# A change to a kernel

A Trainium2 kernel in raw Bass. Each change is traced through the code before it is run; then its result is given, and at the end why.

## The inputs

From the reference program:

~~~python
D_MODEL = 1024
BATCH = 1
SEQ = 512
DEPTH = 2
N_MIXERS = 2
N_A_LAYERS = (DEPTH + 1) // 2
N_B_LAYERS = DEPTH // 2
CONV_KERNEL = 31
POOL_WINDOWS = (2, 4, 8, 16)
N_POOL_GROUPS = len(POOL_WINDOWS)
POOL_GROUP_DIM = D_MODEL // N_POOL_GROUPS
D_FF = ((8 * D_MODEL // 3 + 127) // 128) * 128
FFN_CONV_KERNEL = 3
RMS_EPS = 1e-6
LN_EPS = 1e-5
kernel_name = "hybrid_conformerconv_msnpool_convffn"
_drawn_inputs = setup_inputs
def setup_inputs(seed: int = 0) -> dict:
    key = jax.random.key(seed)
    ks = jax.random.split(key, 24)
    f32 = jnp.float32
    D, G, Cg = D_MODEL, N_POOL_GROUPS, POOL_GROUP_DIM
    nrm = lambda k, shape, sc: jax.random.normal(k, shape, f32) * sc
    gain = lambda k, shape: 1.0 + 0.05 * jax.random.normal(k, shape, f32)
    return {
        "x": jax.random.normal(ks[0], (BATCH, SEQ, D), f32),
        "norm_mix": gain(ks[1], (DEPTH, D)),
        "norm_ffn": gain(ks[2], (DEPTH, D)),
        "conv_w_pw1": nrm(ks[3], (N_A_LAYERS, D, 2 * D), D ** -0.5),
        "conv_b_pw1": nrm(ks[4], (N_A_LAYERS, 2 * D), 0.02),
        "conv_w_dw": nrm(ks[5], (N_A_LAYERS, CONV_KERNEL, D), CONV_KERNEL ** -0.5),
        "conv_b_dw": nrm(ks[6], (N_A_LAYERS, D), 0.02),
        "conv_ln_g": gain(ks[7], (N_A_LAYERS, D)),
        "conv_ln_b": nrm(ks[8], (N_A_LAYERS, D), 0.02),
        "conv_w_pw2": nrm(ks[9], (N_A_LAYERS, D, D), D ** -0.5),
        "conv_b_pw2": nrm(ks[10], (N_A_LAYERS, D), 0.02),
        "pool_w": nrm(ks[11], (N_B_LAYERS, G, Cg, Cg), Cg ** -0.5),
        "pool_b": nrm(ks[12], (N_B_LAYERS, D), 0.02),
        "pool_scale": gain(ks[13], (N_B_LAYERS, D)),
        "ffn_w_up": nrm(ks[14], (DEPTH, D, 2 * D_FF), D ** -0.5),
        "ffn_w_dw": nrm(ks[15], (DEPTH, FFN_CONV_KERNEL, D_FF), FFN_CONV_KERNEL ** -0.5),
        "ffn_b_dw": nrm(ks[16], (DEPTH, D_FF), 0.02),
        "ffn_w_down": nrm(ks[17], (DEPTH, D_FF, D), D_FF ** -0.5),
        "final_norm": gain(ks[18], (D,)),
    }
def setup_inputs(seed=0):
    import zlib
    import numpy as np
    out = dict(_drawn_inputs(seed))
    spreads = {}
    factors = {'conv_b_pw1': 4.253,
     'conv_ln_b': 5.035,
     'conv_b_pw2': 3.193,
     'pool_b': 4.289,
     'ffn_b_dw': 4.644}
    for name, (base, spread) in spreads.items():
        noise = np.random.default_rng([zlib.crc32(name.encode()), seed]).standard_normal(out[name].shape)
        drawn = base * np.exp(spread * noise) if base else spread * noise
        out[name] = __import__('jax').numpy.asarray(drawn.astype(out[name].dtype))
    for name, factor in factors.items():
        out[name] = (out[name] * factor).astype(out[name].dtype)
    return out
~~~

## The kernel

This version passes the check below. Parts that the changes do not touch are left out, as marked.

~~~python
import concourse.bass as bass
from concourse import mybir
from contextlib import ExitStack
P = 128
D = 1024
T = 512
FF = 2816
KD = D // P
KF = FF // P
UNIT = 8 * 2 * P
PART = UNIT // 4
PARTS = 4
# ... lines 13 to 18 left out
GROUP = D // len(WINDOWS)
BLOCKS = T // P
HT = T // 2
BAND = 3 * P
START = 16
BAND_COLS = len(WINDOWS) * (BAND + START)
RMS_EPS = 1e-6
LN_EPS = 1e-5
DEPTH = 2
PW1_STEPS = 4
# ... lines 29 to 35 stand in the diff
EARLY = 6
LATE = KF - EARLY
LATE_GROUPS = {6: 4, 10: 8, 14: 12}
END_GROUPS = {18: 2, 20: 4}
END = 4
ORDER = (1, 5, 6, 3, 7, 2, 4)
PRODUCTS = len(ORDER)
PLACE = {product: n for n, product in enumerate(ORDER)}
RING = 4
MIXED = {5: 0, 6: 1, 7: 2, 4: 3}
ACT_TILES, GATE_TILES = 0, 1
TURNS = ((1, ACT_TILES), (1, GATE_TILES), (5, ACT_TILES), (5, GATE_TILES), (6, ACT_TILES), (6, GATE_TILES), (3, ACT_TILES), (3, GATE_TILES),
         (7, ACT_TILES), (7, GATE_TILES), (2, ACT_TILES), (4, ACT_TILES), (2, GATE_TILES), (4, GATE_TILES))
ADDED = {5: 1, 6: 2, 3: 3, 7: 4}
FIRST, FIFTH, SECOND, LOW = 1, 2, 3, 4
# ... lines 51 to 53 left out
M_UP = [M_PW2 + PW2_STEPS, 0]
M_DOWN = [M_UP[0] + PLAIN, 0]
M_POOL = M_DOWN[0] + DOWN_STEPS
M_UP[1] = M_POOL + 1
M_DOWN[1] = M_UP[1] + PLAIN
DRAINED_PW1, DRAINED_UP = 0, (PW1_STEPS, PW1_STEPS + PLAIN)
# ... lines 60 to 99 left out
def build(nc, x_in, vecs, ident_in, band_in, w_pw1, w_pw2, w_up, w_down, w_pool, out):
    f32, f32r = mybir.dt.float32, mybir.dt.float32r
    ALU, ACT = mybir.AluOpType, mybir.ActivationFunctionType
    MUL, ADD, SUB = ALU.mult, ALU.add, ALU.subtract
    ctx = ExitStack()
    with ctx:
# ... lines 106 to 130 left out
        u_hi = place("u_hi", [P, EARLY, T], f32r)
        U_LO = at[0]
        u_lo = place("u_lo", [P, KF, T], f32r)
        u_sum = place("u_sum", [P, KF, T], f32, U_LO)
        SIDE_AT = at[0]
        late_hi = place("late_hi", [P, LATE, T], f32r)
        H_HI = at[0]
# ... lines 138 to 142 left out
        RING_AT = at[0]
# ... lines 144 to 147 left out
        pair_hi = [place(f"pair_hi{n}", [P, 2, KH, P], f32r, RING_AT + 8192 * n) for n in range(RING)]
        pair_lo = [place(f"pair_lo{n}", [P, 2, KH, P], f32r, RING_AT + 8192 * n + 4096) for n in range(RING)]
        pair_sum = [place(f"pair_sum{n}", [P, 2, KH, P], f32, RING_AT + 8192 * n + 4096) for n in range(RING)]
        raw_both = place("raw_both", [P, 2, 2, KH, 2, P], f32, W_RAW)
        raw_corner = [place(f"raw_corner{n}", [P, 2, KH, P], f32, H_HI + 8192 + 4096 * n) for n in range(2)]
# ... lines 153 to 210 left out
        bank = [ctx.enter_context(nc.psum_tensor(f"bank{b}", [P, T], f32)) for b in range(8)]
# ... lines 212 to 221 left out
        unit_done = sems("unit_done")
        drained = sems("drained", 4)
# ... lines 224 to 245 left out
        silu_done, act_scaled = sems("silu_done"), sems("act_scaled")
        u_rounded, u_split = sems("u_rounded"), sems("u_split")
        near_loaded, far_loaded, corner_loaded = sem("near_loaded"), sem("far_loaded"), sems("corner_loaded")
        weights_added, pair_rounded, pair_split, pair_done, act_done = sem("weights_added"), sem("pair_rounded"), sem("pair_split"), sem("pair_done"), sem("act_done")
# ... lines 250 to 252 left out
        h_scaled, mixed_added, mixed_rounded, mixed_split = sem("h_scaled"), sem("mixed_added"), sem("mixed_rounded"), sem("mixed_split")
        as_is_rounded, as_is_split = sem("as_is_rounded"), sem("as_is_split")
# ... lines 255 to 267 left out
        def as_f32(ap):
            return ap.bitcast(f32)
# ... lines 270 to 281 left out
        def job(layer, i, n):
            return step_of(layer, i) * PRODUCTS + n
# ... lines 284 to 299 left out
        def corner_here(queue, layer, i):
            here = [n for n in range(PLAIN, UP_STEPS) if n % 2 == i % 2]
            queue.wait_ge(corner_loaded[i % 2], 32 * (len(here) * layer + here.index(i) + 1))
# ... lines 303 to 306 left out
        def _(sp):
            def load_x(n, first, last):
                sp.dma_start(x_res[:, first:last, :], x_in[:, first:last, :]).then_inc(x_loaded[n], 16)
            def load_part(n):
                at_part = slice(n * PART, (n + 1) * PART)
                sp.dma_start(w_raw[0][:, at_part], w_pw1[1][:, at_part]).then_inc(part_loaded[n] if n < PARTS - 1 else raw_loaded[0], 16)
            sp.dma_start(par[:, 0:N_FIRST], vecs[:, 0:N_FIRST]).then_inc(par_loaded, 16)
# ... lines 314 to 322 left out
            def load_step(source, first, m, columns):
                for s in range(2):
                    sp.wait_ge(w_split[s], m)
                    sp.dma_start(w_raw[s][:, 0:columns], source[first + s]).then_inc(raw_loaded[s], 16)
            sp.dma_start(w_raw[1][:, :], w_pw1[0]).then_inc(raw_loaded[1], 16)
            sp.dma_start(par[:, N_FIRST:N_COLS], vecs[:, N_FIRST:N_COLS]).then_inc(taps_loaded, 16)
            sp.dma_start(ident[:, :], ident_in).then_inc(ident_loaded, 16)
            with sp.Fori(1, PW1_STEPS) as i:
                for s in range(2):
                    sp.wait_ge(w_split[s], M_PW1 + i)
                    sp.dma_start(w_raw[s][:, :], w_pw1[2 * i + 1 - s]).then_inc(raw_loaded[s], 16)
            load_step(w_pw2, 0, M_PW2, UNIT)
            for n in range(len(CONV_TILES)):
                for q in ((0, 1, 2, 3), (0, 1), (0, 1), ())[n]:
                    sp.wait_ge(even_drained, (0, QUADS, QUADS + STAGED)[n] + q + 1)
                    gather(sp, n, q)
            load_step(w_pw2, 2, M_PW2 + 1, UNIT)
            for layer in range(DEPTH):
                if layer == 1:
                    for t in range(2):
                        sp.wait_ge(gate_used[t], FAST)
                    sp.dma_start(band_raw[:, :], band_in).then_inc(band_loaded, 16)
                    load_step(w_pool, 0, M_POOL, POOL_UNIT)
                for i in range(PLAIN):
                    load_step(w_up, 2 * i + 2 * UP_STEPS * layer, M_UP[layer] + i, UNIT)
                for i in range(PLAIN, UP_STEPS):
                    step = step_of(layer, i)
# ... lines 350 to 361 stand in the diff
                        sp.wait_ge(weights_added, 4 * step)
# ... lines 363 to 368 stand in the diff
                        sp.dma_start(raw_both[:, s, 1, :, 0, :], blocks[1, 0][:, s, :, :]).then_inc(far_loaded, 16)
                sp.wait_ge(weights_added, 4 * FAST * (layer + 1))
                sp.wait_ge(pair_split, job(layer, UP_STEPS - 1, PLACE[2]) + 1)
                for s in range(2):
                    sp.dma_start(w_raw[s][:, 0:DOWN_UNIT], w_down[s + 2 * DOWN_STEPS * layer]).then_inc(raw_loaded[s], 16)
                with sp.Fori(1, DOWN_STEPS) as e:
                    load_step(w_down, 2 * e + 2 * DOWN_STEPS * layer, M_DOWN[layer] + e, DOWN_UNIT)
            for h in range(2):
                for c in range(0, KD, 1 + h):
                    sp.wait_ge(out_ready, KD // 2 * h + c // 2 + 1)
                    sp.dma_start(out[:, c, h * HT:(h + 1) * HT], out_sb[:, c, h * HT:(h + 1) * HT]).then_inc(out_stored, 16)
            sp.wait_ge(out_stored, 16 * 2 * KD)
        @block.gpsimd
        def _(pool):
            def split_late(layer, c):
                pool.wait_ge(late_rounded, LATE * layer + c + 1)
                nc.gpsimd.tensor_tensor(u_lo[:, EARLY + c, :], u_sum[:, EARLY + c, :], as_f32(late_hi[:, c, :]), SUB).then_inc(late_split, 1)
# ... lines 386 to 402 left out
            def split(s, m):
                pool.wait_ge(w_rounded[s], m + 1)
                nc.gpsimd.tensor_tensor(w_lo[s][:, :], w_raw[s][:, :], as_f32(w_hi[s][:, :]), SUB).then_inc(w_split[s], 1)
            def split_even(n):
                pool.wait_ge(even_rounded, n + 1)
                nc.gpsimd.tensor_tensor(even_lo[:, n, :, :], by_phase(glu_even[:, n % 2, :]), as_f32(even_hi[:, n, :, :]), SUB).then_inc(even_split, 1)
            def build_lo(n):
                nc.gpsimd.tensor_tensor(block_lo[:, n * ENTRIES:(n + 1) * ENTRIES, :], quad_mask[:, :].unsqueeze(1).broadcast_to([P, ENTRIES, QUAD]),
                                        as_f32(tap_lo[:, n, :]).unsqueeze(2).broadcast_to([P, ENTRIES, QUAD]), MUL).then_inc(lo_built, 1)
# ... lines 412 to 484 left out
        def _(act):
# ... lines 486 to 601 left out
            nc.scalar.activation(near_r[:, :], bank[BANK_MEAN][:, :], ACT.Copy).then_inc(near_copied, 1)
# ... lines 603 to 622 left out
            nc.scalar.activation(delta_tok[:, :], bank[BANK_DEV][:, 0:T:P], ACT.Copy, scale=1.0 / D).then_inc(delta_copied, 1)
# ... lines 624 to 627 left out
            def swish(c, tokens, n):
# ... lines 629 to 631 left out
                nc.scalar.activation(v_hi[:, c, tokens], conv_out[:, c, tokens], ACT.Copy).then_inc(v_rounded, 1)
# ... lines 633 to 636 left out
            def pw2_step(j, next_m):
                for s in range(2):
                    for t in range(2):
                        c = 4 * j + 2 * s + t
                        act.wait_ge(x_updated, X_PW2 + c + 1)
                        round_x(c, "ffn0", S_PW2 + c, t, f_hi)
                    round_unit(s, next_m, UNIT)
            for j in range(PW2_STEPS):
                pw2_step(j, M_PW2 + j + 1)
            def conv_middle(layer, i, t):
# ... lines 647 to 652 stand in the diff
                m, f = M_UP[layer], DRAINED_UP[layer]
                if 0 < i < PLAIN - 1:
                    round_unit(0, m + i + 1, UNIT)
                for t in range(2):
                    act.wait_ge(drained[t], f + i + 1)
                    conv_middle(layer, i, t)
                if i == PLAIN - 1:
                    round_pair(layer, PLAIN, 1)
                for t in range(2):
                    silu(layer, i, t)
                if i == 1:
                    round_as_is(layer, 1)
                    round_mixed(layer, 5)
                    round_mixed(layer, 6)
                if i == PLAIN - 1:
                    round_pair(layer, PLAIN, 5)
# ... lines 669 to 683 stand in the diff
                nc.scalar.activation(mixed[n][:, 0, :, :], mixed_whole[n][:, :, :], ACT.Copy).then_inc(mixed_rounded, 1)
            def round_as_is(layer, n):
                act.wait_ge(h_scaled, KD * layer + KH * (n + 1))
                if n == 0:
                    nc.scalar.activation(as_is[0][:, 0, 0, :, :], as_is_whole[0][:, 0, 1, :, :], ACT.Copy).then_inc(as_is_rounded, 1)
                else:
                    nc.scalar.activation(as_is[1][:, :, 0, :, :], as_is_whole[1][:, :, 1, :, :], ACT.Copy).then_inc(as_is_rounded, 1)
            def round_pair(layer, i, product):
                n, step = PLACE[product], step_of(layer, i)
                slot = slot_of(i, n)
                slot_free(act, layer, i, n)
                if product == 1:
                    act.wait_ge(near_loaded, 32 * (step + 1))
                    source = raw_pair(0, 0)
                elif product == 2:
                    act.wait_ge(far_loaded, 32 * (step + 1))
                    source = raw_pair(1, 0)
                elif product == 4:
                    corner_here(act, layer, i)
                    source = raw_corner[i % 2][:, :, :, :]
                else:
                    act.wait_ge(weights_added, 4 * step + ADDED[product])
                    source = pair_sum[slot][:, :, :, :]
                nc.scalar.activation(pair_hi[slot][:, :, :, :], source, ACT.Copy).then_inc(pair_rounded, 1)
            def copy_gate(layer, i, which):
                step, product = step_of(layer, i), {FIRST: 1, FIFTH: 5, SECOND: 6}[which]
                edge, low = gate_bank(i, 0), gate_bank(i, 1)
                act.wait_ge(pair_done, job(layer, i, PLACE[product]) + 1)
                if which == FIRST:
                    if step:
                        act.wait_ge(gate_added, 2 * step)
                    if i == PLAIN:
                        for t in range(2):
                            act.wait_ge(act_scaled[t], PLAIN * (layer + 1))
                if which == FIFTH:
                    dst, src = gate_fifth, edge[:, HT:T]
                else:
                    dst, src = gate_first_two[:, 0:HT] if which == FIRST else gate_first_two[:, HT:T], low[:, 0:HT]
                nc.scalar.activation(dst, src, ACT.Copy).then_inc(gate_copied, 1)
            def copy_first(layer, i):
                act.wait_ge(act_done, job(layer, i, PLACE[1]) + 1)
                if step_of(layer, i):
                    act.wait_ge(edge_added, step_of(layer, i))
                nc.scalar.activation(first_two[:, 0:HT], bank[BANK_LOW][:, 0:HT], ACT.Copy).then_inc(bank_copied, 1)
            def copy_fifth(layer, i):
                act.wait_ge(act_done, job(layer, i, PLACE[5]) + 1)
                if step_of(layer, i):
                    act.wait_ge(corner_added, step_of(layer, i))
                nc.scalar.activation(fifth, bank[BANK_EDGE][:, HT:T], ACT.Copy).then_inc(bank_copied, 1)
            def copy_second(layer, i):
                act.wait_ge(act_done, job(layer, i, PLACE[6]) + 1)
                nc.scalar.activation(first_two[:, HT:T], bank[BANK_LOW][:, 0:HT], ACT.Copy).then_inc(bank_copied, 1)
            def copy_low(layer, i):
                act.wait_ge(act_done, job(layer, i, PLACE[4]) + 1)
                act.wait_ge(conv3_done[1], UP_STEPS * layer + i)
                nc.scalar.activation(act_in[:, 1, 2:2 + HT], bank[BANK_LOW][:, 0:HT], ACT.Copy).then_inc(bank_copied, 1)
            def round_late(layer, c):
                act.wait_ge(pair_done, job(layer, UP_STEPS - 1, PLACE[(5, 6, 7, 4)[c // 4]]) + 1)
                if EARLY + c < 2 * PLAIN:
                    act.wait_ge(drained[2 + c % 2], DRAINED_UP[layer] + PLAIN)
                else:
                    act.wait_ge(gate_used[c % 2], step_of(layer, (EARLY + c) // 2) + 1)
                nc.scalar.activation(late_hi[:, c, :], u_sum[:, EARLY + c, :], ACT.Copy).then_inc(late_rounded, 1)
            def round_down(layer):
                act.wait_ge(raw_loaded[0], 16 * (M_DOWN[layer] + 1))
                act.wait_ge(pair_done, job(layer, UP_STEPS - 1, PLACE[1]) + 1)
                nc.scalar.activation(down_hi[:, :], w_raw[0][:, 0:DOWN_UNIT], ACT.Copy).then_inc(w_rounded[0], 1)
            def fast_step(layer, i):
                last, step = i == UP_STEPS - 1, step_of(layer, i)
                copy_first(layer, i)
                round_pair(layer, i, 3)
                copy_gate(layer, i, FIRST)
                if i > PLAIN:
                    silu(layer, i - 1, 1)
                copy_fifth(layer, i)
                round_pair(layer, i, 7)
# ... lines 760 to 765 stand in the diff
                copy_gate(layer, i, SECOND)
                round_pair(layer, i, 4)
                if last:
                    for c in range(4, 8):
                        round_late(layer, c)
                    round_down(layer)
                else:
# ... lines 773 to 786 left out
                else:
                    act.wait_ge(pair_done, job(layer, i, PLACE[2]) + 1)
# ... lines 789 to 794 left out
            def round_band():
                act.wait_ge(band_loaded, 16)
                nc.scalar.activation(band[:, :], band_raw[:, :], ACT.Copy).then_inc(band_rounded, 1)
            def down_step(layer, j, columns):
                m = M_DOWN[layer]
                for t in range(2):
# ... lines 801 to 806 left out
                    if layer == 1:
                        nc.scalar.activation(chunk(x_res, 2 * j + t), chunk(x_res, 2 * j + t), ACT.Copy, scale=col("final", 2 * j + t)).then_inc(final_scaled, 1)
            for layer in range(DEPTH):
                if layer == 1:
                    act.wait_ge(raw_loaded[0], 16 * (M_UP[1] + 1))
                    act.wait_ge(unit_done[1], M_POOL)
                    nc.scalar.activation(up_hi[:, :], w_raw[0][:, :], ACT.Copy).then_inc(w_rounded[0], 1)
# ... lines 814 to 865 left out
        def _(dve):
            V = nc.vector
            def split_unit(s, m, columns):
                dve.wait_ge(w_rounded[s], m + 1)
                V.tensor_tensor(w_lo[s][:, 0:columns], w_raw[s][:, 0:columns], as_f32(w_hi[s][:, 0:columns]), SUB).then_inc(w_split[s], 1)
# ... lines 871 to 995 left out
            V.scalar_tensor_tensor(var_bank, var_tok[:, :], -1.0, var_bank, MUL, ADD).then_inc(var_step, 1)
# ... lines 997 to 1000 left out
            def centre(c):
                V.tensor_tensor(conv_out[:, c, :], conv_out[:, c, :], bank[BANK_DELTA][:, :], SUB).then_inc(centred, 1)
# ... lines 1003 to 1008 left out
            V.tensor_tensor(conv_out[:, 0, 0:HT], conv_out[:, 0, 0:HT], bank[BANK_HALF][:, 0:HT], MUL).then_inc(normed, 1)
            centre(1)
            dve.wait_ge(spread_mm, 1)
            V.tensor_tensor(conv_out[:, 0, HT:T], conv_out[:, 0, HT:T], bank[BANK_SUM][:, HT:T], MUL).then_inc(normed, 1)
            for c in range(1, KD):
                dve.wait_ge(centred, c + 1)
                V.tensor_tensor(conv_out[:, c, :], conv_out[:, c, :], bank[BANK_SUM][:, :], MUL).then_inc(normed, 1)
# ... lines 1016 to 1018 left out
            for j in range(PW2_STEPS):
                for s in range(2):
                    for t in range(2):
                        c = 4 * j + 2 * s + t
                        dve.wait_ge(unit_done[s], M_PW2 + j + 1)
# ... lines 1024 to 1027 left out
                    split_unit(s, M_PW2 + j + 1, UNIT)
            def conv_rest(layer, i, t):
                w, done = COL["ffn_dw"] + 4 * (layer * KF + 2 * i + t), UP_STEPS * layer + i + 1
                dve.wait_ge(tap2_done[t], done)
                V.scalar_tensor_tensor(y_of(i, t), act_in[:, t, 1:1 + T], par[:, w + 1:w + 2], y_of(i, t), MUL, ADD).then_inc(tap1_done[t], 1)
                dve.wait_ge(tap1_done[t], done)
                V.scalar_tensor_tensor(y_of(i, t), act_in[:, t, 0:T], par[:, w:w + 1], y_of(i, t), MUL, ADD).then_inc(conv3_done[t], 1)
            def plain_step(layer, i):
                m = M_UP[layer]
                for t in range(2):
                    dve.wait_ge(unit_done[0], m + i + 1)
                    V.tensor_tensor(act_in[:, t, 2:2 + T], bank[t][:, :], rms[:, :], MUL).then_inc(drained[t], 1)
# ... lines 1040 to 1048 stand in the diff
                for t in range(2):
                    dve.wait_ge(silu_done[t], UP_STEPS * layer + i + 1)
                    V.tensor_tensor(y[:, t, :], y[:, t, :], rms[:, :], MUL).then_inc(act_scaled[t], 1)
                if i == PLAIN - 1:
                    add_pair(layer, PLAIN, 6)
# ... lines 1054 to 1089 stand in the diff
                    V.scalar_tensor_tensor(as_is_whole[c // KH][:, :, 1, c % KH, :], x_res[:, c, :].rearrange("p (h t) -> p h t", h=2), col(norm, c), rms[:, :].rearrange("p (h t) -> p h t", h=2), MUL, MUL).then_inc(h_scaled, 1)
            def split_as_is(layer, n):
                dve.wait_ge(as_is_rounded, 2 * layer + n + 1)
                dve.wait_ge(mixed_added, 4 * (layer + 1))
                if n == 0:
                    V.tensor_tensor(as_is[0][:, 0, 1, :, :], as_is_whole[0][:, 0, 1, :, :], as_f32(as_is[0][:, 0, 0, :, :]), SUB).then_inc(as_is_split, 1)
                else:
                    V.tensor_tensor(as_is[1][:, :, 1, :, :], as_is_whole[1][:, :, 1, :, :], as_f32(as_is[1][:, :, 0, :, :]), SUB).then_inc(as_is_split, 1)
            def add_mixed(layer, product):
                near, far = [[whole[:, half, 1, :, :] for half in range(2)] for whole in as_is_whole]
                whole = [part[:, :, :] for part in mixed_whole]
                dve.wait_ge(h_scaled, KD * (layer + 1))
                if layer or MIXED[product]:
                    dve.wait_ge(mixed_added, 4 * layer + MIXED[product])
                a, b = {5: (near[1], near[0]), 6: (far[1], whole[0]), 7: (far[1], near[1]), 4: (far[0], whole[1])}[product]
                V.tensor_tensor(whole[MIXED[product]], a, b, SUB).then_inc(mixed_added, 1)
            def split_mixed(layer, product):
                n = MIXED[product]
                dve.wait_ge(mixed_rounded, 4 * layer + n + 1)
                dve.wait_ge(mixed_added, 4 * (layer + 1))
                V.tensor_tensor(mixed[n][:, 1, :, :], mixed_whole[n][:, :, :], as_f32(mixed[n][:, 0, :, :]), SUB).then_inc(mixed_split, 1)
            def add_pair(layer, i, product):
                n, step = PLACE[product], step_of(layer, i)
                dst, one, two = [pair_sum[slot_of(i, m)][:, :, :, :] for m in (n, PLACE[5], PLACE[6])]
                slot_free(dve, layer, i, n)
                if product == 5:
                    dve.wait_ge(near_loaded, 32 * (step + 1))
                    corner_here(dve, layer, i)
                    V.tensor_tensor(dst, raw_pair(0, 1), raw_corner[i % 2][:, :, :, :], ADD).then_inc(weights_added, 1)
                if product == 6:
                    dve.wait_ge(weights_added, 4 * step + 1)
                    V.tensor_tensor(dst, one, raw_pair(0, 0), SUB).then_inc(weights_added, 1)
                if product == 3:
                    dve.wait_ge(far_loaded, 32 * (step + 1))
                    dve.wait_ge(weights_added, 4 * step + 2)
                    V.tensor_tensor(dst, raw_pair(1, 0), two, SUB).then_inc(weights_added, 1)
                if product == 7:
                    V.tensor_tensor(dst, raw_pair(0, 0), raw_pair(0, 1), SUB).then_inc(weights_added, 1)
            def split_pair(layer, i, product):
                n, step = PLACE[product], step_of(layer, i)
                slot = slot_of(i, n)
                dve.wait_ge(pair_rounded, job(layer, i, n) + 1)
# ... lines 1132 to 1136 left out
                V.tensor_tensor(pair_lo[slot][:, :, :, :], source, as_f32(pair_hi[slot][:, :, :, :]), SUB).then_inc(pair_split, 1)
            def add_corner(layer, i):
                dve.wait_ge(act_done, job(layer, i, PLACE[7]) + 1)
                dve.wait_ge(bank_copied, ACT_COPIES * step_of(layer, i) + FIFTH)
                V.tensor_tensor(act_in[:, 1, 2 + HT:2 + T], bank[BANK_LOW][:, 0:HT], fifth, ADD).then_inc(corner_added, 1)
            def add_edge(layer, i):
                dve.wait_ge(act_done, job(layer, i, PLACE[2]) + 1)
                dve.wait_ge(bank_copied, ACT_COPIES * step_of(layer, i) + SECOND)
                V.tensor_tensor(act_in[:, 0, 2:2 + T], bank[BANK_EDGE][:, :], first_two, ADD).then_inc(edge_added, 1)
            def add_gate_corner(layer, i):
                low = gate_bank(i, 1)
                dve.wait_ge(pair_done, job(layer, i, PLACE[7]) + 1)
                dve.wait_ge(gate_copied, GATE_COPIES * step_of(layer, i) + FIFTH)
                V.tensor_tensor(low[:, HT:T], low[:, 0:HT], gate_fifth, ADD).then_inc(gate_added, 1)
            def add_gate_edge(layer, i):
                edge = gate_bank(i, 0)
                dve.wait_ge(pair_done, job(layer, i, PLACE[2]) + 1)
                dve.wait_ge(gate_copied, GATE_COPIES * step_of(layer, i) + SECOND)
                V.tensor_tensor(edge[:, :], edge[:, :], gate_first_two, ADD).then_inc(gate_added, 1)
            def use_gate(layer, i, t):
                dve.wait_ge(silu_done[t], UP_STEPS * layer + i + 1)
                dve.wait_ge(gate_added, 2 * (step_of(layer, i) + 1))
                if t:
                    dve.wait_ge(pair_done, job(layer, i, PLACE[4]) + 1)
                V.tensor_tensor(u_sum[:, 2 * i + t, :], gate_bank(i, t)[:, :], y[:, t, :], MUL).then_inc(gate_used[t], 1)
            def split_end(layer, c):
                dve.wait_ge(late_rounded, LATE * layer + c + 1)
                V.tensor_tensor(u_lo[:, EARLY + c, :], u_sum[:, EARLY + c, :], as_f32(late_hi[:, c, :]), SUB).then_inc(end_split, 1)
            def split_down(layer):
                dve.wait_ge(w_rounded[0], M_DOWN[layer] + 1)
                dve.wait_ge(pair_done, job(layer, UP_STEPS - 1, PLACE[3]) + 1)
                V.tensor_tensor(down_lo[:, :], w_raw[0][:, 0:DOWN_UNIT], as_f32(down_hi[:, :]), SUB).then_inc(w_split[0], 1)
            def fast_step(layer, i):
                last = i == UP_STEPS - 1
                if i > PLAIN:
                    add_pair(layer, i, 3)
                    split_pair(layer, i, 6)
                    conv_rest(layer, i - 1, 1)
                add_pair(layer, i, 7)
                split_pair(layer, i, 3)
# ... lines 1177 to 1182 stand in the diff
                    split_pair(layer, i, 4)
                    split_pair(layer, i + 1, 1)
                add_corner(layer, i)
                if last:
                    split_pair(layer, i, 4)
# ... lines 1188 to 1203 stand in the diff
                    split_end(layer, LATE - 3)
                    use_gate(layer, i, 1)
                    split_end(layer, LATE - 2)
                    split_end(layer, LATE - 1)
            def down_step(layer, j, columns, first=False):
                m = M_DOWN[layer]
                for t in range(len(columns)):
                    e = 2 * j + t
                    split_unit(0, m + e + 1, columns[t])
                    dve.wait_ge(unit_done[1], m + e + 1)
                    V.tensor_tensor(chunk(x_res, e), first_bank(t, first)[:, :], chunk(x_res, e), ADD).then_inc(x_updated, 1)
                    if len(columns) == 1:
                        split_unit(1, m + e + 1, columns[t])
# ... lines 1217 to 1222 left out
                    split_unit(1, m + e + 1, columns[t])
            for layer in range(DEPTH):
                if layer == 1:
# ... lines 1226 to 1229 left out
                    def split_maps(group):
                        for j in range(BLOCKS):
                            dve.wait_ge(map_rounded, BLOCKS * group + j // 2 * 2 + 2)
                            at_group = slice(group * GROUP, (group + 1) * GROUP)
                            V.scalar_tensor_tensor(map_lo[:, j, at_group], map_bank(group, j), root_tok[:, j:j + 1], as_f32(map_hi[:, j, at_group]), MUL, SUB).then_inc(map_split, 1)
                    def split_updated(c):
                        dve.wait_ge(h_rounded, H_POOL + c + 1)
                        V.scalar_tensor_tensor(f_lo[:, c, :], x_res[:, c, :], col("ffn1", c), as_f32(f_hi[:, c, :]), MUL, SUB).then_inc(h_split, 1)
                    def update(c):
# ... lines 1239 to 1243 left out
                        V.scalar_tensor_tensor(start_sum[:, 0:w - 1], src[:, 0:w - 1], float(w), inv_count[:, 0:w - 1], MUL, MUL).then_inc(start_scaled, 1)
                        dve.wait_ge(start_scaled, c + 1)
                        V.scalar_tensor_tensor(x_res[:, c, 0:w - 1], start_sum[:, 0:w - 1], gain, x_res[:, c, 0:w - 1], MUL, ADD).then_inc(start_added, 1)
                        dve.wait_ge(start_added, c + 1)
                        V.scalar_tensor_tensor(x_res[:, c, w - 1:T], src[:, w - 1:T], gain, x_res[:, c, w - 1:T], MUL, ADD).then_inc(x_updated, 1)
# ... lines 1249 to 1296 left out
        def _(pe):
# ... lines 1298 to 1356 left out
            def first_unit():
                for k in range(KD):
# ... lines 1359 to 1365 left out
                    hi, lo = h_hi[:, k, :], h_lo[:, k, :]
# ... lines 1367 to 1468 left out
            def first_pw2():
# ... lines 1470 to 1479 left out
                for s in range(2):
                    for t in range(2):
                        M.matmul(bank[2 * s + t][:, :], w_hi[s][:, t * P:(t + 1) * P], v_lo[:, 0, :], start=False, stop=False, skip_group_check=True)
                for k in range(1, KD):
                    pe.wait_ge(v_rounded, k + 2)
                    a, b = [[w[0][:, (2 * k + t) * P:(2 * k + t + 1) * P] for t in range(2)] for w in (w_hi, w_lo)]
                    for t in range(2):
                        M.matmul(bank[t][:, :], a[t], v_hi[:, k, :], start=False, stop=False, skip_group_check=True)
                        M.matmul(bank[t][:, :], b[t], v_hi[:, k, :], start=False, stop=False, skip_group_check=True)
                    pe.wait_ge(v_split, k + 1)
                    for t in range(2):
                        last = M.matmul(bank[t][:, :], a[t], v_lo[:, k, :], start=False, stop=k == KD - 1, skip_group_check=True)
                last.then_inc(unit_done[0], 1)
            first_pw2()
            for k in range(1, KD):
                for t in range(2):
                    a, b = [w[1][:, (2 * k + t) * P:(2 * k + t + 1) * P] for w in (w_hi, w_lo)]
                    M.matmul(bank[2 + t][:, :], a, v_hi[:, k, :], start=False, stop=False, skip_group_check=True)
                    M.matmul(bank[2 + t][:, :], a, v_lo[:, k, :], start=False, stop=False, skip_group_check=True)
                    last = M.matmul(bank[2 + t][:, :], b, v_hi[:, k, :], start=False, stop=k == KD - 1, skip_group_check=True)
            last.then_inc(unit_done[1], 1)
# ... lines 1501 to 1504 left out
            def plain_step(layer, i):
                h = h_chunks(H_PW2, 6) if layer == 0 else h_chunks(H_POOL, 2)
                for s in range(2):
                    wait_drained((2 * s, 2 * s + 1), DRAINED_UP[layer] + i)
                    at_pool = i == 0 and layer == 1
                    unit(s, M_UP[layer] + i, f_hi, f_lo, second_norm if at_pool and s == 1 else h, weights=(up_hi, up_lo) if at_pool and s == 0 else None)
                    if i == 0 and layer == 0 and s == 0:
                        sum_channels(1)
            def product(layer, i, which, tiles):
                step, n = step_of(layer, i), PLACE[which]
                slot = slot_of(i, n)
                if tiles == ACT_TILES:
# ... lines 1517 to 1525 stand in the diff
                    if which == 5 and step:
                        pe.wait_ge(edge_added, step)
                    if which in (6, 7, 3):
                        pe.wait_ge(bank_copied, ACT_COPIES * step + {6: FIRST, 7: SECOND, 3: FIFTH}[which])
                    if which == 4:
                        pe.wait_ge(corner_added, step + 1)
                else:
                    edge, low = gate_bank(i, 0), gate_bank(i, 1)
                    if which == 1 and i == PLAIN + 1:
                        wait_drained((2, 3), DRAINED_UP[layer] + PLAIN)
                    if which == 1 and step > 1:
                        for t in range(2):
                            pe.wait_ge(gate_used[t], step - 1)
                    if which in (6, 7, 3):
                        pe.wait_ge(gate_copied, GATE_COPIES * step + {6: FIRST, 7: SECOND, 3: FIFTH}[which])
                    if which == 4:
                        pe.wait_ge(gate_added, 2 * step + 1)
                half = slice(HT, T) if which in (5, 3) else slice(0, HT)
                dst = (low if which in (1, 6, 7, 4) else edge)[:, half]
                if which in MIXED:
                    hi, lo = [mixed[MIXED[which]][:, part, :, :] for part in range(2)]
# ... lines 1547 to 1560 stand in the diff
                    at_block = slice((2 * h + b) * P, (2 * h + b + 1) * P)
                    M.matmul(bank[BANKS_LAST[h][1]][:, b:b + 1], sumsq[:, at_block], ones[:, 0:1], start=b == 0, stop=False, skip_group_check=True)
            def stat_half(h):
                pe.wait_ge(half_squared, h + 1)
                for b in range(2):
                    at_block = slice((2 * h + b) * P, (2 * h + b + 1) * P)
                    last = M.matmul(bank[BANKS_LAST[h][1]][:, b:b + 1], sq[:, 1, at_block], ones[:, 0:1], start=False, stop=True, skip_group_check=True)
# ... lines 1568 to 1571 left out
            def last_half(h):
# ... lines 1573 to 1575 left out
                for s in range(2):
                    pe.wait_ge(w_split[s], M_DOWN[1] + KD)
                    for k in range(DOWN_K):
                        kk = s * DOWN_K + k
                        last = three_passes(dst, s, k * P, u_high(kk)[:, at_half], u_lo[:, kk, at_half], kk == 0, kk == KF - 1)
# ... lines 1581 to 1588 left out
            def first_down_unit(layer, s):
# ... lines 1590 to 1594 left out
                for t in range(2):
                    pe.wait_ge(u_split[t], EARLY // 2 * (layer + 1))
                pe.wait_ge(late_rounded, LATE * layer + at + whole - EARLY)
# ... lines 1598 to 1640 left out
            for layer in range(DEPTH):
                if layer == 1:
                    for group in range(len(WINDOWS)):
                        slot = group // 2
# ... lines 1645 to 1650 left out
                        for j in range(BLOCKS):
                            for k in range(2):
                                c, at_w = 2 * group + k, ((group % 2) * 2 + k) * GROUP
                                tok_hi, tok_lo = h_hi[:, c, j * P:(j + 1) * P], h_lo[:, c, j * P:(j + 1) * P]
                                hi, lo = w_hi[slot][:, at_w:at_w + GROUP], w_lo[slot][:, at_w:at_w + GROUP]
# ... lines 1656 to 1743 left out
~~~

## The check

Each version is built for the chip and then run in the instruction-level simulator with its race detector on. The run must end, and the outputs must be finite and agree with the reference within bounds. A version can fail by a data race, a semaphore race, a deadlock, NaN or inf, wrong values, a read of memory that it has not written, or a refusal by the build. The simulator fills memory that was never written with NaN and refuses most reads of bytes that still belong to an earlier tile.

## Change 1, to the kernel above

~~~diff
--- before.py
+++ after.py
@@ -29,7 +29,7 @@
 PW2_STEPS = 2
 UP_STEPS = KF // 2
 DOWN_STEPS = KD
-PLAIN = 4
+PLAIN = 3
 FAST = UP_STEPS - PLAIN
 UNIT_HALF = UNIT // 2
 KH = KD // 2
@@ -350,12 +350,6 @@
                     blocks = w_up[2 * (i + UP_STEPS * layer):2 * (i + UP_STEPS * layer) + 2].rearrange("s p (h k t c) -> h t p s k c", h=2, k=KH, t=2)
                     rows = w_up[2 * (i + UP_STEPS * layer):2 * (i + UP_STEPS * layer) + 2].rearrange("s p (h k t c) -> p s h k t c", h=2, k=KH, t=2)
                     if i == PLAIN:
-                        sp.wait_ge(mixed_added, 4 * (layer + 1))
-                    elif i > PLAIN + 1:
-                        sp.wait_ge(pair_split, job(layer, i - 2, PLACE[4]) + 1)
-                    for s in range(2):
-                        sp.dma_start(raw_corner[i % 2][:, s, :, :], blocks[1, 1][:, s, :, :]).then_inc(corner_loaded[i % 2], 16)
-                    if i == PLAIN:
                         for s in range(2):
                             sp.wait_ge(w_split[s], M_UP[layer] + PLAIN)
                     else:
@@ -363,6 +357,12 @@
                         sp.wait_ge(pair_split, job(layer, i - 1, PLACE[1]) + 1)
                     for s in range(2):
                         sp.dma_start(raw_both[:, s, 0, :, :, :], rows[:, s, 0, :, :, :]).then_inc(near_loaded, 16)
+                    if i == PLAIN:
+                        sp.wait_ge(mixed_added, 4 * (layer + 1))
+                    elif i > PLAIN + 1:
+                        sp.wait_ge(pair_split, job(layer, i - 2, PLACE[4]) + 1)
+                    for s in range(2):
+                        sp.dma_start(raw_corner[i % 2][:, s, :, :], blocks[1, 1][:, s, :, :]).then_inc(corner_loaded[i % 2], 16)
                     if i > PLAIN:
                         sp.wait_ge(pair_split, job(layer, i - 1, PLACE[2]) + 1)
                     for s in range(2):
@@ -647,6 +647,8 @@
                 w = COL["ffn_dw"] + 4 * (layer * KF + 2 * i + t)
                 nc.scalar.activation(y_of(i, t), act_in[:, t, 2:2 + T], ACT.Identity, scale=par[:, w + 2:w + 3], bias=par[:, w + 3:w + 4]).then_inc(tap2_done[t], 1)
             def silu(layer, i, t):
+                if i == PLAIN:
+                    act.wait_ge(u_split[t], EARLY // 2 * (layer + 1))
                 act.wait_ge(conv3_done[t], UP_STEPS * layer + i + 1)
                 nc.scalar.activation(y[:, t, :], y_of(i, t), ACT.Silu).then_inc(silu_done[t], 1)
             def plain_step(layer, i):
@@ -669,15 +671,17 @@
                     round_pair(layer, PLAIN, 6)
                 else:
                     round_unit(1, m + i + 1, UNIT)
-                if i < EARLY // 2:
+                if i < PLAIN - 1:
                     for t in range(2):
-                        act.wait_ge(drained[2 + t], f + i + 1)
-                        nc.scalar.activation(u_hi[:, 2 * i + t, :], y[:, t, :], ACT.Copy).then_inc(u_rounded[t], 1)
+                        round_u(layer, i, t)
                 if i == 0:
                     round_as_is(layer, 0)
                 if i == 1:
                     round_mixed(layer, 7)
                     round_mixed(layer, 4)
+            def round_u(layer, i, t):
+                act.wait_ge(drained[2 + t], DRAINED_UP[layer] + i + 1)
+                nc.scalar.activation(u_hi[:, 2 * i + t, :], y[:, t, :], ACT.Copy).then_inc(u_rounded[t], 1)
             def round_mixed(layer, product):
                 n = MIXED[product]
                 act.wait_ge(mixed_added, 4 * layer + n + 1)
@@ -760,6 +764,9 @@
                 copy_gate(layer, i, FIFTH)
                 round_pair(layer, i, 2)
                 copy_second(layer, i)
+                if i == PLAIN:
+                    for t in range(2):
+                        round_u(layer, i - 1, t)
                 if last:
                     for c in range(4):
                         round_late(layer, c)
@@ -1040,9 +1047,10 @@
                 if 0 < i < PLAIN - 1:
                     split_unit(0, m + i + 1, UNIT)
                 if i == PLAIN - 1:
-                    add_pair(layer, PLAIN, 5)
+                    split_as_is(layer, 0)
                 conv_rest(layer, i, 0)
                 if i == PLAIN - 1:
+                    add_pair(layer, PLAIN, 5)
                     split_pair(layer, PLAIN, 1)
                 conv_rest(layer, i, 1)
                 before_gate(layer, i)
@@ -1054,36 +1062,34 @@
                     split_pair(layer, PLAIN, 5)
                     add_pair(layer, PLAIN, 3)
                     split_pair(layer, PLAIN, 6)
+                    return
                 for t in range(2):
-                    dve.wait_ge(act_scaled[t], PLAIN * layer + i + 1)
-                    dve.wait_ge(unit_done[1], m + i + 1)
-                    V.tensor_tensor(y[:, t, :] if i < EARLY // 2 else u_sum[:, 2 * i + t, :], bank[2 + t][:, :], y[:, t, :], MUL).then_inc(drained[2 + t], 1)
-                if i < PLAIN - 1:
-                    split_unit(1, m + i + 1, UNIT)
-                for t in range(2 if i < EARLY // 2 else 0):
-                    dve.wait_ge(u_rounded[t], EARLY // 2 * layer + i + 1)
-                    V.tensor_tensor(u_lo[:, 2 * i + t, :], y[:, t, :], as_f32(u_hi[:, 2 * i + t, :]), SUB).then_inc(u_split[t], 1)
+                    use_plain(layer, i, t)
+                split_unit(1, m + i + 1, UNIT)
+                for t in range(2):
+                    split_u(layer, i, t)
                 behind_gate(layer, i)
+            def use_plain(layer, i, t):
+                dve.wait_ge(act_scaled[t], PLAIN * layer + i + 1)
+                dve.wait_ge(unit_done[1], M_UP[layer] + i + 1)
+                V.tensor_tensor(y[:, t, :], bank[2 + t][:, :], y[:, t, :], MUL).then_inc(drained[2 + t], 1)
+            def split_u(layer, i, t):
+                dve.wait_ge(u_rounded[t], EARLY // 2 * layer + i + 1)
+                V.tensor_tensor(u_lo[:, 2 * i + t, :], y[:, t, :], as_f32(u_hi[:, 2 * i + t, :]), SUB).then_inc(u_split[t], 1)
             def before_gate(layer, i):
                 if i == 0:
                     scale_h(layer, 0, 2)
                 if i == 1:
-                    add_mixed(layer, 5)
-                    add_mixed(layer, 6)
-                if i == 2:
-                    split_as_is(layer, 0)
+                    for product in (5, 6, 7, 4):
+                        add_mixed(layer, product)
+                if i == PLAIN - 1:
+                    split_as_is(layer, 1)
             def behind_gate(layer, i):
                 if i == 0:
                     scale_h(layer, 2, KD)
                 if i == 1:
-                    add_mixed(layer, 7)
-                    add_mixed(layer, 4)
                     split_mixed(layer, 5)
                     split_mixed(layer, 6)
-                if i == 2:
-                    split_as_is(layer, 1)
-                    split_mixed(layer, 7)
-                    split_mixed(layer, 4)
             def scale_h(layer, first, last):
                 norm = "ffn0" if layer == 0 else "ffn1"
                 for c in range(first, last):
@@ -1177,6 +1183,10 @@
                 if i > PLAIN:
                     use_gate(layer, i - 1, 0)
                     use_gate(layer, i - 1, 1)
+                else:
+                    split_mixed(layer, 7)
+                    use_plain(layer, i - 1, 0)
+                    use_plain(layer, i - 1, 1)
                 split_pair(layer, i, 7)
                 split_pair(layer, i, 2)
                 if not last:
@@ -1188,16 +1198,22 @@
                 if not last:
                     add_pair(layer, i + 1, 5)
                 add_gate_corner(layer, i)
+                if i == PLAIN:
+                    split_mixed(layer, 4)
                 add_edge(layer, i)
                 if last:
                     split_down(layer)
                 conv_rest(layer, i, 0)
                 add_gate_edge(layer, i)
+                if i == PLAIN:
+                    split_u(layer, i - 1, 0)
+                    split_u(layer, i - 1, 1)
                 if not last:
                     add_pair(layer, i + 1, 6)
                     split_pair(layer, i + 1, 5)
                 else:
                     use_gate(layer, i, 0)
+                    dve.wait_ge(pair_done, job(layer, i, PLACE[4]) + 1)
                     split_unit(1, M_DOWN[layer], DOWN_UNIT)
                     conv_rest(layer, i, 1)
                     split_end(layer, LATE - 4)
@@ -1517,9 +1533,9 @@
                     edge, low = bank[BANK_EDGE], bank[BANK_LOW]
                     if i == PLAIN:
                         if which in MIXED:
-                            pe.wait_ge(mixed_split, 4 * layer + MIXED[which] + 1)
+                            pe.wait_ge(mixed_rounded, 4 * layer + MIXED[which] + 1)
                         else:
-                            pe.wait_ge(as_is_split, 2 * layer + (1 if which == 1 else 2))
+                            pe.wait_ge(as_is_rounded, 2 * layer + (1 if which == 1 else 2))
                     pe.wait_ge(pair_rounded, job(layer, i, n) + 1)
                     if which == 1 and step:
                         pe.wait_ge(bank_copied, ACT_COPIES * step)
@@ -1547,14 +1563,23 @@
                 else:
                     at, tokens = {1: (0, 0), 2: (1, 0), 3: (1, 1)}[which]
                     hi, lo = [as_is[at][:, tokens, part, :, :] for part in range(2)]
+                weights = [pair_hi[slot][:, tiles, k, :] for k in range(KH)]
+                early = i == PLAIN and tiles == ACT_TILES
                 for k in range(KH):
-                    weights = pair_hi[slot][:, tiles, k, :]
-                    M.matmul(dst, weights, hi[:, k, :], start=which in (1, 5) and k == 0, stop=False, skip_group_check=True)
-                    M.matmul(dst, weights, lo[:, k, :], start=False, stop=False, skip_group_check=True)
+                    M.matmul(dst, weights[k], hi[:, k, :], start=which in (1, 5) and k == 0, stop=False, skip_group_check=True)
+                    if not early:
+                        M.matmul(dst, weights[k], lo[:, k, :], start=False, stop=False, skip_group_check=True)
                 if tiles == ACT_TILES:
                     pe.wait_ge(pair_split, job(layer, i, n) + 1)
                 for k in range(KH):
-                    last = M.matmul(dst, pair_lo[slot][:, tiles, k, :], hi[:, k, :], start=False, stop=which in (2, 3, 4) and k == KH - 1, skip_group_check=True)
+                    last = M.matmul(dst, pair_lo[slot][:, tiles, k, :], hi[:, k, :], start=False, stop=which in (2, 3, 4) and k == KH - 1 and not early, skip_group_check=True)
+                if early:
+                    if which in MIXED:
+                        pe.wait_ge(mixed_split, 4 * layer + MIXED[which] + 1)
+                    else:
+                        pe.wait_ge(as_is_split, 2 * layer + (1 if which == 1 else 2))
+                    for k in range(KH):
+                        last = M.matmul(dst, weights[k], lo[:, k, :], start=False, stop=which in (2, 3, 4) and k == KH - 1, skip_group_check=True)
                 last.then_inc(act_done if tiles == ACT_TILES else pair_done, 1)
             def stat_early(h):
                 for b in range(2):
~~~

### Trace

1. Hunks in order.
 - `PLAIN = 3`: FAST becomes 8. `M_*`, `DRAINED_UP`, `corner_here` and job counts follow.
 - SP: the `raw_corner` load moves behind the near `raw_both` load.
 - ACT `silu`: a `u_split` wait at i == PLAIN.
 - ACT: `round_u` (y to `u_hi`) is split out, and for i = 2 runs in the first fast step.
 - DVE `plain_step`: `split_as_is(0)` comes first, `add_pair(5)` later, the last step returns early; `use_plain` and `split_u` become helpers.
 - DVE gates: all four `add_mixed` run at i = 1.
 - DVE `fast_step`: at PLAIN it gains `split_mixed(7)`, `use_plain`, `split_mixed(4)`, `split_u`; at the end a `pair_done` wait stands before `split_unit(1, M_DOWN)`.
 - PE `product`: at PLAIN the ACT tiles put the `lo` activation pass last.

2. Constants. UP_STEPS is 11, so fast steps are i = 3..10. `corner_here` gives 3,5,7,9 and 4,6,8,10: four per parity per layer, which the loop over i loads. Plain u tiles are 0..5, equal to EARLY, so the branch `EARLY + c < 2 * PLAIN` in `round_late` is never taken. c = 0 waits `gate_used[0]` for step i = 3; c = 15 waits for (6+15)//2 = 10. Both are incremented by `use_gate`.

3. Weight units. `round_unit(0, m+i+1)` and its split run at i = 1 only, giving w_split[0] = M_UP+3. `split_unit(1, ...)` runs at i = 0,1, giving M_UP+3. SP waits `w_split[s] >= M_UP[layer] + PLAIN` = M_UP+3 before `raw_both`. The counts agree.

4. SP order. Can near before corner lock? Near of step i waits `weights_added 4*step` and the split of product 1 of i-1. Those DVE instructions need only the corner of i-1, queued earlier. The first reader of corner i is `add_pair(i, 5)`, which needs near i as well. At PLAIN corner waits `mixed_added` 4*(layer+1), reached at i = 1. For i > PLAIN+1 the wait on product 4 of i-2 moves with the load. No cycle.

5. Does earlier `mixed_added` open a hazard on `raw_corner`? It sits at H_HI+8192. The last reader that the count protects is `add_mixed` itself; four increments still mean four completed subtractions, chained by `dve.wait_ge(mixed_added, ...)`. `split_mixed` and `split_as_is` each wait for all four before writing. Placement lines are left out; the guard keeps its meaning.

6. ACT in plain i = 1: `round_as_is(1)` needs h_scaled 8, given at the end of DVE i = 0; `round_mixed(5)`, `(6)` need counts 1 and 2, then 7 and 4 need 3 and 4. DVE gives all four in `before_gate(1)`, before any wait on ACT's later silu results. Closed.

7. DVE i = 2: `split_as_is(0)`, conv 0, `add_pair(5)`, `split_pair(1)`, conv 1, `split_as_is(1)`, then the multiplications by rms and the pair work. ACT does conv_middle for both t, `round_pair(1)`, silu 0 and 1, `round_pair(5)`, `(6)`. `split_pair(1)` needs a round that ACT issues before silu, so nothing closes a loop. The as_is split counts go 1, 2 per layer as PE expects.

8. `use_plain` for i = 2 runs in DVE `fast_step(3)` after `split_mixed(7)`. It waits `act_scaled` 3 per layer and `unit_done[1]` = M_UP+3, then writes y and increments `drained[2+t]` to DRAINED_UP+3. ACT's `round_u(layer, 2, t)` waits exactly that; `split_u` waits `u_rounded` 3 per layer. ACT reaches `round_u` after `copy_second`, which needs 6A. Products up to 6 need splits DVE has already issued. No loop.

9. Who overwrites y next? `silu(layer, 3, 0)` on ACT and later `silu(layer, 3, 1)`. The new line waits `u_split[t] >= 3*(layer+1)`: three increments per layer from i = 0,1,2. Could this lock? `split_u` follows `conv_rest(3, 0)` and `add_gate_edge`. The latter needs `copy_gate(SECOND)`, earlier on ACT than `round_pair(4)`, and 2G from PE. The exact place of silu 0 is left out, but it already waits for `conv_rest(3, 0)`, which follows `split_pair(4, 1)` and `add_gate_corner` on DVE, so ACT's `round_pair` for those precedes it. `split_u` itself needs only `round_u`. Closed.

10. PE at step 3: 1A waits as_is_rounded, pair_split, as_is_split. 4A comes after 7A, 7G and 2A. It waits for `mixed_split` 4, which DVE gives after `add_gate_corner`; that needs 7G and the FIFTH copy only. `split_mixed(4)` stands before `add_edge`, so 2A is not needed for it, and 2G behind 4A is not needed either. If `split_mixed(4)` stood behind `add_gate_edge`, 2G would wait behind 4A for ever; it does not.

11. Accumulation in the early path. `start` is still on k = 0 of products 1 and 5 only. The Trainium skill's PSUM page says a start flag clears the whole bank's bits over the written quadrants; no second start is added, so the three passes add in another order to the same sum. `stop` moves to the last matmul. `lo` in gate turns follows the ACT turn of the same product on the in-order PE, so its wait covers both. `mixed[...][0]` and `[1]` are separate halves, so a hi read beside the lo write does not touch it.

12. Ring slots. `slot_of(i, n)` takes no layer, so its sequence presumably restarts per layer. With RING 4, old FAST 7 put product 4 of the last step at index 48, slot 0; FAST 8 puts it at 55, slot 3. If `w_lo[1]` shares that slot, `split_unit(1, M_DOWN)` would race with 4G; the added `dve.wait_ge(pair_done, job(layer, i, PLACE[4]) + 1)` covers it. 4G needs nothing DVE issues afterwards: `corner_added` and `gate_added` 2*step+1 are earlier. ACT's rounding into `w_hi[1]` lies in left-out lines; one visible line there waits for product 2, which would sit in slot 2.

13. PSUM. `use_plain` now reads banks 2 and 3 during step 3. The gate at i == PLAIN+1 waits `wait_drained((2, 3), DRAINED_UP + PLAIN)`, so step 3 must use another pair. `gate_bank` is left out: if it went by the parity of i instead of its distance from PLAIN, the pairs would swap. The printed wait is written relative to PLAIN, and nothing shown contradicts it.

14. Last step: w_down loads wait `weights_added 4*FAST*(layer+1)` = 32 per layer, four adds by eight steps. Legality: the helpers use operands that existed before, DVE reads one PSUM input in `use_plain`, and no allocation grows in the diff.

15. Weighing. No printed line gives a fault. The riskiest access is silu of step 3 writing y while `u_hi` and `u_lo` of step 2 are still made from it; `act.wait_ge(u_split[t], EARLY // 2 * (layer + 1))` closes it. The remaining doubt is the unseen `gate_bank` and ACT's last-step roundings, where a failure would be a data race. The forecast is a pass.

Verdict before the run: it passes the check (chance of passing: 77 in 100).

### Result

The version passed the check.

## Why change 1 passed

A near version failed with a data race:

~~~text
RaceCondition: Single-core race (core 0)
READ(y_95) without proper synchronization with prior op WRITE(y_95) which is Activation instruction #233, but this READ is only synchronized with Activation instructions through #230.
Prior Instruction I-1086 : ACT Activation wait:S[conv3_done0]>=4 out=[dt.float32@y_95_set:[[1024, 128], [1, 512]]] in=[dt.float32@bank0_set:[[512, 128], [1, 512]], 0, 1, 0] func=ActivationFunctionType.Silu  update:S[silu_done0]++1
[cut]
~~~

From that version to this one (the hunks that bear on the fault; 2 others are left out):

~~~diff
--- before.py
+++ after.py
@@ -648,4 +648,6 @@
                 nc.scalar.activation(y_of(i, t), act_in[:, t, 2:2 + T], ACT.Identity, scale=par[:, w + 2:w + 3], bias=par[:, w + 3:w + 4]).then_inc(tap2_done[t], 1)
             def silu(layer, i, t):
+                if i == PLAIN:
+                    act.wait_ge(u_split[t], EARLY // 2 * (layer + 1))
                 act.wait_ge(conv3_done[t], UP_STEPS * layer + i + 1)
                 nc.scalar.activation(y[:, t, :], y_of(i, t), ACT.Silu).then_inc(silu_done[t], 1)
~~~

The risky spot is `y`. With `PLAIN = 3` the last plain step's gate product is made in the first fast step: `use_plain` writes `y[:, t, :]`, ACT's `round_u` copies it to `u_hi`, and DVE's `split_u` reads `y` again for `u_lo`. The next writer is ACT's `silu(layer, 3, t)`, also into `y[:, t, :]`. Its old wait, `conv3_done[t]`, does not cover `split_u` for t = 0: there DVE issues `conv_rest(layer, i, 0)` before `split_u(layer, i - 1, 0)`.

The added `act.wait_ge(u_split[t], EARLY // 2 * (layer + 1))` orders them. Three `split_u` increments per layer and t (i = 0, 1, 2) meet it exactly.

The near version lacks those two lines. Its message names the Silu with `wait:S[conv3_done0]>=4`, which is layer 0, i = 3, t = 0, and a READ of `y_95` synchronised with Activation only through #230, while the Silu is #233. The reading instruction is cut; of the printed DVE reads of `y`, only `split_u(layer, 2, 0)` can come after this Silu without a `silu_done` wait, and its own ACT wait is `u_rounded[0]`. The rule comes from the message and the code: a wait on the copy's increment does not cover a later ACT write.

The two other differing hunks are not printed; in the passing version both splits are waited for before `lo` is read.

The trace in hindsight. The forecast was right. Step 9 decided it: it asks who overwrites `y`, names the `u_split` wait and recounts three increments per layer, and step 15 ranks it first. The near run's race is that same access.

Step 10's "that needs 7G and the FIFTH copy only" is true of `add_gate_corner`; `split_mixed` also waits `mixed_rounded` and `mixed_added`, both met in plain i = 1, so the closure stands.

Step 9 could only bound silu 0 by its wait, since its call lies in left-out lines. Step 12 rested on a guessed `slot_of` and on `w_lo[1]` perhaps sharing a slot. Step 13 rested on the unseen `gate_bank`. The pass settles those doubts for the simulator; a chip was not run.

To carry over. When a buffer's last reader is moved into a later step, check that the next writer of that buffer on another engine is ordered behind that reader, for example by a wait for the reader's own semaphore or, where the reader is a compute instruction, for the increment of a compute instruction that its engine issues behind it, since a wait on an earlier stage of the chain does not cover it.
